# A change to a kernel

A Trainium2 kernel in Tile for eight cores. Each change is traced through the code before it is run; then its result is given, and at the end why.

## The reference

~~~python
import jax, jax.numpy as jnp
from jax import lax
import numpy as np
D_MODEL = 1024
BATCH = 1
SEQ = 2048
DEPTH = 1
D_MIX = D_MODEL
D_MLSTM = D_MIX // 2
D_CONV = D_MIX - D_MLSTM
N_MLSTM_HEADS = 4
HEAD_DIM = D_MLSTM // N_MLSTM_HEADS
N_CONV_GROUPS = 4
CONV_GROUP_DIM = D_CONV // N_CONV_GROUPS
CONV_WIDTH = 31
QK_CONV_WIDTH = 4
CHUNK = 128
D_FF = 4 * D_MODEL
EPS = 1e-6
D_IN_PROJ = 4 * D_MLSTM + 2 * N_MLSTM_HEADS + 2 * D_CONV
kernel_name = "hybrid_mlstm_conformerconv_sqrelu_sandwich"
def rms_norm(x, w):
    xf = x.astype(jnp.float32)
    y = xf * lax.rsqrt(jnp.mean(xf * xf, axis=-1, keepdims=True) + EPS)
    return (y * w.astype(jnp.float32)).astype(x.dtype)
def causal_depthwise_conv(x, w, b):
    width, ch = w.shape
    y = lax.conv_general_dilated(
        x, w[:, None, :].astype(x.dtype), window_strides=(1,), padding=((width - 1, 0),),
        dimension_numbers=("NWC", "WIO", "NWC"), feature_group_count=ch)
    return y + b.astype(x.dtype)
def mlstm_chunkwise(q, k, v, i_pre, f_pre):
    B, H, S, dh = q.shape
    nc = S // CHUNK
    def to_chunks(t):
        t = t.reshape((B, H, nc, CHUNK) + t.shape[3:])
        return jnp.moveaxis(t, 2, 0)
    q = q * (dh ** -0.5)
    log_f = jax.nn.log_sigmoid(f_pre)
    b_cum = jnp.cumsum(to_chunks(log_f), axis=-1)
    causal = jnp.tril(jnp.ones((CHUNK, CHUNK), dtype=bool))
    def step(carry, xs):
        C, n, m = carry
        qc, kc, vc, li, bc = xs
        inter = bc + m[..., None]
        D = bc[..., :, None] - bc[..., None, :] + li[..., None, :]
        D = jnp.where(causal, D, -jnp.inf)
        m_row = jnp.maximum(inter, jnp.max(D, axis=-1))
        w_inter = jnp.exp(inter - m_row)
        P = jnp.einsum("bhld,bhsd->bhls", qc, kc) * jnp.exp(D - m_row[..., None])
        num = w_inter[..., None] * jnp.einsum("bhld,bhde->bhle", qc, C) + jnp.einsum("bhls,bhse->bhle", P, vc)
        den = w_inter * jnp.einsum("bhld,bhd->bhl", qc, n) + jnp.sum(P, axis=-1)
        h = num / jnp.maximum(jnp.abs(den), jnp.exp(-m_row))[..., None]
        b_last = bc[..., -1]
        g = b_last[..., None] - bc + li
        m_new = jnp.maximum(b_last + m, jnp.max(g, axis=-1))
        decay = jnp.exp(b_last + m - m_new)
        wk = jnp.exp(g - m_new[..., None])[..., None] * kc
        C_new = decay[..., None, None] * C + jnp.einsum("bhsd,bhse->bhde", wk, vc)
        n_new = decay[..., None] * n + jnp.sum(wk, axis=-2)
        return (C_new, n_new, m_new), h
    init = (jnp.zeros((B, H, dh, dh), jnp.float32), jnp.zeros((B, H, dh), jnp.float32),
            jnp.zeros((B, H), jnp.float32))
    xs = (to_chunks(q), to_chunks(k), to_chunks(v), to_chunks(i_pre), b_cum)
    _, h = lax.scan(step, init, xs)
    return jnp.moveaxis(h, 0, 2).reshape(B, H, S, dh)
def setup_float32(seed: int = 0) -> dict:
    key = jax.random.key(0)
    ks = jax.random.split(key, 20)
    f32 = jnp.float32
    def gain(k, shape):
        return (1.0 + 0.1 * jax.random.normal(k, shape)).astype(f32)
    def dense(k, shape, fan_in):
        return (jax.random.normal(k, shape) * fan_in ** -0.5).astype(f32)
    f_bias = jnp.linspace(3.0, 6.0, N_MLSTM_HEADS)[None, :] + 0.1 * jax.random.normal(ks[4], (DEPTH, N_MLSTM_HEADS))
    i_bias = 0.1 * jax.random.normal(ks[5], (DEPTH, N_MLSTM_HEADS))
    return {
        "x": jax.random.normal(ks[0], (BATCH, SEQ, D_MODEL), f32),
        "pre_mix_norm_w": gain(ks[1], (DEPTH, D_MODEL)),
        "w_in": dense(ks[2], (DEPTH, D_MODEL, D_IN_PROJ), D_MODEL),
        "qk_conv_w": dense(ks[3], (DEPTH, QK_CONV_WIDTH, 2 * D_MLSTM), QK_CONV_WIDTH),
        "qk_conv_b": (0.02 * jax.random.normal(ks[6], (DEPTH, 2 * D_MLSTM))).astype(f32),
        "gate_bias": jnp.concatenate([i_bias, f_bias], axis=-1).astype(f32),
        "mlstm_norm_w": gain(ks[7], (DEPTH, D_MLSTM)),
        "conv_w": dense(ks[8], (DEPTH, CONV_WIDTH, D_CONV), CONV_WIDTH),
        "conv_b": (0.02 * jax.random.normal(ks[9], (DEPTH, D_CONV))).astype(f32),
        "conv_norm_w": gain(ks[10], (DEPTH, D_CONV)),
        "conv_norm_b": (0.02 * jax.random.normal(ks[11], (DEPTH, D_CONV))).astype(f32),
        "w_out": dense(ks[12], (DEPTH, D_MIX, D_MODEL), D_MIX),
        "post_mix_norm_w": gain(ks[13], (DEPTH, D_MODEL)),
        "pre_mlp_norm_w": gain(ks[14], (DEPTH, D_MODEL)),
        "w_ff1": dense(ks[15], (DEPTH, D_MODEL, D_FF), D_MODEL),
        "w_ff2": dense(ks[16], (DEPTH, D_FF, D_MODEL), D_FF),
        "post_mlp_norm_w": gain(ks[17], (DEPTH, D_MODEL)),
    }
def reference_float32(x, pre_mix_norm_w, w_in, qk_conv_w, qk_conv_b, gate_bias, mlstm_norm_w, conv_w, conv_b,
              conv_norm_w, conv_norm_b, w_out, post_mix_norm_w, pre_mlp_norm_w, w_ff1, w_ff2, post_mlp_norm_w):
    B, S, _ = x.shape
    H, dh = N_MLSTM_HEADS, HEAD_DIM
    for layer in range(DEPTH):
        h_in = rms_norm(x, pre_mix_norm_w[layer])
        proj = jnp.einsum("bsd,de->bse", h_in, w_in[layer])
        o1 = 2 * D_MLSTM
        o2 = o1 + D_MLSTM
        o3 = o2 + D_MLSTM
        o4 = o3 + 2 * H
        o5 = o4 + D_CONV
        qk_raw, v_raw, o_pre, gates, conv_val, conv_gate = (
            proj[..., :o1], proj[..., o1:o2], proj[..., o2:o3], proj[..., o3:o4], proj[..., o4:o5], proj[..., o5:])
        qk = jax.nn.silu(causal_depthwise_conv(qk_raw, qk_conv_w[layer], qk_conv_b[layer]))
        q, k = qk[..., :D_MLSTM], qk[..., D_MLSTM:]
        gates = gates.astype(jnp.float32) + gate_bias[layer].astype(jnp.float32)
        i_pre = jnp.transpose(gates[..., :H], (0, 2, 1))
        f_pre = jnp.transpose(gates[..., H:], (0, 2, 1))
        def heads(t):
            return jnp.transpose(t.reshape(B, S, H, dh), (0, 2, 1, 3)).astype(jnp.float32)
        h_tilde = mlstm_chunkwise(heads(q), heads(k), heads(v_raw), i_pre, f_pre)
        mu = jnp.mean(h_tilde, axis=-1, keepdims=True)
        var = jnp.mean(jnp.square(h_tilde - mu), axis=-1, keepdims=True)
        h_norm = (h_tilde - mu) * lax.rsqrt(var + EPS)
        h_norm = jnp.transpose(h_norm, (0, 2, 1, 3)).reshape(B, S, D_MLSTM)
        y_mlstm = (jax.nn.sigmoid(o_pre.astype(jnp.float32)) * h_norm
                   * mlstm_norm_w[layer].astype(jnp.float32)).astype(x.dtype)
        u = conv_val * jax.nn.sigmoid(conv_gate)
        u = causal_depthwise_conv(u, conv_w[layer], conv_b[layer])
        uf = u.astype(jnp.float32).reshape(B, S, N_CONV_GROUPS, CONV_GROUP_DIM)
        mu_c = jnp.mean(uf, axis=-1, keepdims=True)
        var_c = jnp.mean(jnp.square(uf - mu_c), axis=-1, keepdims=True)
        uf = ((uf - mu_c) * lax.rsqrt(var_c + EPS)).reshape(B, S, D_CONV)
        uf = uf * conv_norm_w[layer].astype(jnp.float32) + conv_norm_b[layer].astype(jnp.float32)
        y_conv = jax.nn.silu(uf).astype(x.dtype)
        y = jnp.einsum("bse,ed->bsd", jnp.concatenate([y_mlstm, y_conv], axis=-1), w_out[layer])
        x = x + rms_norm(y, post_mix_norm_w[layer])
        h2 = rms_norm(x, pre_mlp_norm_w[layer])
        a = jax.nn.relu(jnp.einsum("bsd,df->bsf", h2, w_ff1[layer]))
        m_out = jnp.einsum("bsf,fd->bsd", a * a, w_ff2[layer])
        x = x + rms_norm(m_out, post_mlp_norm_w[layer])
    return x
_drawn_inputs = setup_float32
def setup_float32(seed=0):
    import zlib
    import numpy as np
    out = dict(_drawn_inputs(seed))
    spreads = {}
    factors = {'qk_conv_b': 4.72, 'conv_norm_b': 4.86}
    for name, (base, spread) in spreads.items():
        noise = np.random.default_rng([zlib.crc32(name.encode()), seed]).standard_normal(out[name].shape)
        drawn = base * np.exp(spread * noise) if base else spread * noise
        out[name] = __import__('jax').numpy.asarray(drawn.astype(out[name].dtype))
    for name, factor in factors.items():
        out[name] = (out[name] * factor).astype(out[name].dtype)
    return out
def setup_inputs():
    return {k: jnp.asarray(v).astype(jnp.bfloat16) for k, v in setup_float32(0).items()}
def reference(**inputs):
    out = reference_float32(**{k: v.astype(jnp.float32) for k, v in inputs.items()})
    return jax.tree.map(lambda v: v.astype(jnp.bfloat16), out)
~~~

## The kernel

This version passes the check below. Parts that the changes do not touch are left out, as marked.

~~~python
import math
import numpy as np
import concourse.bass as bass
from concourse import mybir
from concourse.expressions import smax
from concourse.libnrt import PhysicalAddress
from concourse.replica_groups import get_dma_mask_from_physical, logical_to_physical_core_id
BF = mybir.dt.bfloat16
F32 = mybir.dt.float32
A = mybir.AluOpType
AF = mybir.ActivationFunctionType
ET = mybir.EngineType
EPS = 1e-6
GROUPS = [list(range(8))]
LNS = math.log(128.0 ** -0.5)
def input_shard_spec():
    return {}
def _bf16_table():
    t = np.zeros((128, 864), np.float32)
    t[:, 0:128] = np.eye(128)
    s = np.arange(128)
    t[:, 224:352] = np.where(s[:, None] > s[None, :], -1e30, 0.0)
    for h in range(4):
        for k in (h, 32 + h, 64 + h):
            t[k, 352 + 128 * h:352 + 128 * (h + 1)] = 1.0
    t[:, 128:192] = (s[:, None] % 64 == np.arange(64)[None, :])
    t[:, 192:224] = (s[:, None] % 32 == np.arange(32)[None, :])
    return t
def _rank_table():
    t = np.zeros((8, 128, 48), np.float32)
    for r in range(8):
        t[r, :, 0] = 1.0 if r > 0 else 0.0
        t[r, :, 8:16] = (np.arange(8) < r)[None, :]
        t[r, :, 16:24] = np.where(np.arange(8) < r, 0.0, -1e30)[None, :]
        for q in range(3):
            for h in range(4):
                t[r, 32 * q + h, 32 + 4 * q + h] = 1.0
        t[r, :, 24:28] = (np.arange(128)[:, None] == np.arange(4)[None, :])
    return t.reshape(8 * 128, 48)
def kernel(tc, ins, outs):
    nc = tc.nc
    out = outs[0]
    V, S, P, T = nc.vector, nc.scalar, nc.gpsimd, nc.tensor
# ... lines 44 to 57 left out
    ):
        sb = tc.alloc_tile_pool(name="act1", bufs=1)
        def mm(name, shape=(128, 512)):
            return pmm.tile(list(shape), F32, tag="mm", name=name)
        warm = cst.tile([128, 8], F32, name="warm")
        V.memset(warm[:], 0.0)
        S.activation(warm[:, 0:1], warm[:, 1:2], AF.Softplus)
        wz = wk.tile([128, 512], BF, tag="jk", bufs=2, name="wz")
        V.memset(wz[:], 0.0)
        cw = cst.tile([32, 512], BF, name="cw")
        V.memset(cw[:], 0.0)
        halfc = cst.tile([128, 8], F32, name="halfc")
        V.memset(halfc[:], -0.5)
        pid = nc.sync.partition_id()
        xt = [sb.tile([128, 1024], BF, name=f"x{j}") for j in range(2)]
        xh = sb.tile([32, 1024], BF, name="xh")
# ... lines 74 to 76 left out
        rt = cst.tile([128, 48], F32, name="rt")
        nc.sync.dma_start(out=rt[:], in_=rt_d[bass.ds(pid * 128, 128), :])
        bi = cst.tile([128, 224], BF, name="bi")
        P.dma_start(out=bi[:], in_=bt_d[:, 0:224])
        ident, eye2, eye32 = bi[:, 0:128], bi[:, 128:192], bi[:, 192:224]
        def vec(nm):
            src = ins[nm][0]
            return src.rearrange("t (k p) -> (t k) p", p=128) if nm == "qk_conv_w" else src.rearrange("(k p) -> k p", p=128)
        vra = cst.tile([48, 128], BF, name="vra")
        vrb = cst.tile([24, 128], BF, name="vrb")
        for nm, o, n in (("pre_mix_norm_w", 0, 8), ("qk_conv_b", 8, 8), ("qk_conv_w", 16, 32)):
            P.dma_start(out=vra[o:o + n, :], in_=vec(nm))
        P.dma_start(out=cw[0:31, :], in_=ins["conv_w"][0])
        wg = cst.tile([128, 8, 8], BF, name="wg")
        nc.sync.dma_start(out=wg[:], in_=w_in[:, :, 2048:2056])
        def wload(src):
            t = wts.tile([128, 8, 512] if src.shape[1] == 8 else [128, 4, 1024], BF, tag="w", name="w")
            nc.sync.dma_start(out=t[:], in_=src)
            return t
        w_k = wload(w_in[:, :, 512:1024])
        gb = cst.tile([4, 2], BF, name="gb")
        nc.sync.dma_start(out=gb[:], in_=ins["gate_bias"][0].rearrange("(g h) -> h g", g=2))
        bt = cst.tile([128, 640], BF, name="bt")
        nc.sync.dma_start(out=bt[:], in_=bt_d[:, 224:864])
        maskneg = bt[:, 0:128]
        def sel(h):
            return bt[:, 128 + 128 * h:256 + 128 * h]
# ... lines 104 to 106 left out
        w_q = wload(w_in[:, :, 0:512])
# ... lines 108 to 110 left out
        def pw_half(out_, in_, n=1):
            P.tensor_tensor(out_, in_, halfc[0:in_.shape[0], 0:n], A.pow)
        pwm = mm("pwm")
        for _ in range(10):
            T.matmul(pwm[:], wz[:, 0:128], wz[:], start=True, stop=True)
        hA = sb.tile([128, 5, 290], BF, name="hA")
        hB = sb.tile([128, 3, 290], BF, name="hB")
        def hT(k, a, b):
            return hA[:, k, a:b] if k < 5 else hB[:, k - 5, a:b]
        vt = cst.tile([128, 48], F32, name="vt")
        vt2 = cst.tile([128, 24], F32, name="vt2")
# ... lines 122 to 126 left out
        def pn_sq(i):
            t, p, _ = xs[i]
            ss = wk.tile([128, 2], F32, tag="ss", bufs=3, name="ss")
            jk = wk.tile([128, 512], BF, tag="jk", bufs=2, name="jk")
            jk2 = wk.tile([128, 512], BF, tag="jk2", bufs=1, name="jk2")
            S.activation(jk[0:p, :], t[:, 0:512], AF.Square, scale=1.0 / 32, accum_out=ss[0:p, 0:1])
            V.scalar_tensor_tensor(jk2[0:p, :], t[:, 512:1024], 1.0 / 1024, t[:, 512:1024], A.mult, A.mult, accum_out=ss[0:p, 1:2])
            ms = wk.tile([128, 2], F32, tag="ms", bufs=3, name="ms")
# ... lines 135 to 139 left out
        def pn_x(i):
            t, p, _ = xs[i]
            xq = wk.tile([128, 1024], BF, tag="xn", name="xq")
            V.tensor_scalar(xq[0:p, :], t[:], msq[i][0:p, 1:2], None, A.mult)
            xqs.append(xq)
        def pn_t(i):
            _, p, _ = xs[i]
            tp = ptp.tile([128, 5, 128], BF, tag="tp", name="tp")
            tq = pmm.tile([128, 3, 128], BF, tag="mm", name="tq")
            for k in range(8):
                dst = tp[:, k, 0:p] if k < 5 else tq[:, k - 5, 0:p]
                T.transpose(dst, xqs[i][0:p, 128 * k:128 * (k + 1)], bi[0:p, 0:p])
            tps.append((tp, tq))
        def pn_e(i):
            _, p, off = xs[i]
            for k in range(5, 8):
                S.activation(hB[:, k - 5, off:off + p], tps[i][1][:, k - 5, 0:p], AF.Copy, scale=pmw[:, k:k + 1])
            V.tensor_tensor(hA[:, :, off:off + p], tps[i][0][:, :, 0:p], pmw[:, 0:5].unsqueeze(2).to_broadcast([128, 5, p]), A.mult)
        pn_sq(0)
        pn_sq(1)
        pv = ptp.tile([128, 1024], BF, tag="tp", name="pv")
# ... lines 161 to 174 left out
        w2c = cst.tile([128, 16, 8], BF, name="w2c")
        S.activation(w2c[:], pw[:], AF.Copy, scale=0.5)
        WD = cst.tile([128, 16, 8, 32], BF, name="WD")
        def wd(g):
            P.tensor_tensor(WD[:, 4 * g:4 * g + 4].rearrange("p a b c -> p (a b) c"), eye32.unsqueeze(1).to_broadcast([128, 32, 32]),
                            w2c[:, 4 * g:4 * g + 4].rearrange("p a b -> p (a b)").unsqueeze(2).to_broadcast([128, 32, 32]), A.mult)
        I4 = rt[0:4, 24:28]
        S12 = rt[0:68, 32:44]
        gbf = cst.tile([4, 2], F32, name="gbf")
        gbn = cst.tile([4, 1], F32, name="gbn")
        zer = sb.tile([4, 256], F32, name="zer")
# ... lines 186 to 188 left out
        pay = sb.tile([128, 4, 130], BF, name="pay")
        P.memset(pay[:], 0.0)
        R = sb.tile([128, 256], BF, name="R")
        P.memset(R[:], 0.0)
        va = sb.tile([128, 2, 4, 130], BF, name="va")
        P.memset(va[:, :, :, 128:130], 1.0)
        u = sb.tile([128, 4, 290], BF, name="u")
        P.memset(u[:, :, 288:290], 0.0)
        US = sb.tile([128, 16, 266], BF, name="US")
        ones4 = cst.tile([4, 128], F32, name="ones4")
        P.memset(ones4[:], 1.0)
        lns = cst.tile([128, 1], F32, name="lns")
        P.memset(lns[:], LNS)
        def row(name, n=256):
            return sb.tile([4, n], F32, name=name)
# ... lines 204 to 211 left out
        stk = sb.tile([68, 256], F32, name="stk")
        P.memset(stk[:], 0.0)
        stk2 = sb.tile([68, 256], F32, name="stk2")
# ... lines 215 to 223 left out
        gpay = sb.tile([4, 2], F32, name="gpay")
        P.tensor_tensor(gpay[:, 0:1], mm_[:, 255:256], nb[:, 255:256], A.subtract)
        P.tensor_scalar(gpay[:, 1:2], nb[:, 255:256], -1.0, None, A.mult)
        gev = sb.tile([4, 8, 2], F32, name="gev")
        every = sb.tile([128, 8, 520], BF, name="every")
        r1, r2 = row("r1"), row("r2")
        hi, mi = sb.tile([4, 256], BF, name="hi"), sb.tile([4, 256], BF, name="mi")
# ... lines 231 to 237 left out
        def qk_mm(w, h, ch, eng):
            ps = mm("pqk")
            for k in range(8):
                T.matmul(ps[:, 0:259], w[:, k, 128 * h:128 * (h + 1)], hT(k, 29, 288), start=(k == 0), stop=(k == 7))
            z = wk.tile([128, 256], F32, tag="z", bufs=6, name="z")
            S.activation(z[:], ps[:, 0:256], AF.Identity, scale=qcw[:, ch:ch + 1], bias=qcb[:, ch:ch + 1])
            for j in range(1, 4):
                eng.scalar_tensor_tensor(z[:], ps[:, j:j + 256], qcw[:, 8 * j + ch:8 * j + ch + 1], z[:], A.mult, A.add)
            return z
        kT = sb.tile([128, 4, 256], BF, name="kT")
        qT = sb.tile([128, 4, 256], BF, name="qT")
        zk = [qk_mm(w_k, h, 4 + h, V) for h in range(4)]
        wd(0)
        for c in range(2):
            ps = mm("pv_")
            for k in range(8):
                T.matmul(ps[:], hT(k, 32 + 128 * c, 160 + 128 * c), w_v[:, k, :], start=(k == 0), stop=(k == 7))
            if c == 0:
                for h in range(2):
                    S.activation(kT[:, h, :], zk[h][:], AF.Silu)
            S.copy(va[:, c, :, 0:128], ps[:].rearrange("p (h e) -> p h e", h=4))
        for h in range(2, 4):
            S.activation(kT[:, h, :], zk[h][:], AF.Silu)
        pc = mm("pc")
        for c in range(2):
            T.matmul(pc[:, 8 * c:8 * c + 8], stk[0:36, 128 * c:128 * c + 128], S12[0:36, 0:8], start=True, stop=True)
        pv2 = ptp.tile([128, 1024], BF, tag="tp", name="pv2")
        T.transpose(pv2[:, 0:24], vrb[:], bi[0:24, 0:24])
        acol = sb.tile([128, 2, 8], F32, name="acol")
        V.tensor_copy(acol[:].rearrange("p a b -> p (a b)"), pc[:, 0:16])
        S.copy(vt2[:], pv2[:, 0:24])
        kw = sb.tile([128, 2, 4, 128], BF, name="kw")
        for c in range(2):
            tp = ptp.tile([128, 8, 128], BF, tag="tp", name="tpk")
            for h in range(4):
                T.transpose(tp[:, h, :], kT[:, h, 128 * c:128 * c + 128], ident)
            V.tensor_tensor(kw[:, c, :, :], tp[:, 0:4, :], acol[:, c, 4:8].unsqueeze(2).to_broadcast([128, 4, 128]), A.mult)
        zq = [qk_mm(w_q, h, h, V) for h in range(2)]
        for hp in range(2):
            ps = mm("pst")
            for h2 in range(2):
                h = 2 * hp + h2
                for c in range(2):
                    T.matmul(ps[:, 129 * h2:129 * h2 + 129], kw[:, c, h, :], va[:, c, h, 0:129], start=(c == 0), stop=(c == 1))
            S.copy(pay[:, 2 * hp:2 * hp + 2, 0:129], ps[:, 0:258].rearrange("p (h e) -> p h e", h=2))
        zq += [qk_mm(w_q, h, h, V) for h in range(2, 4)]
        for h in range(4):
            S.activation(qT[:, h, :], zq[h][:], AF.Silu)
        with tc.collective(replica_groups=GROUPS, shared_outs=[gev[:], every[:]], sems=2) as cc:
            i0 = cc.remote_dma_broadcast_einops(gev[:], gpay[:], remote_sem=cc.sems[0], repeat="R p f -> S p R f")
            i1 = cc.remote_dma_broadcast_einops(every[:], pay[:].rearrange("p h e -> p (h e)"), remote_sem=cc.sems[1], repeat="R p f -> S p R f")
            cc.wait_inc(cc.sems[0], i0, acquire=[gev[:]])
            wd(1)
            cc.wait_inc(cc.sems[1], i1, acquire=[every[:]])
        wd(2)
        wd(3)
        def vg(g):
            pga, pva = mm("pga"), mm("pva")
            for (ps, w) in ((pga, w_ga), (pva, w_va)):
                for k in range(8):
                    T.matmul(ps[:, 0:288], w[:, k, 128 * g:128 * (g + 1)], hT(k, 0, 288), start=(k == 0), stop=(k == 7))
            th = wk.tile([128, 288], BF, tag="th", name="th")
            S.activation(th[:], pga[:, 0:288], AF.Tanh, scale=0.5)
            V.scalar_tensor_tensor(u[:, g, 0:288], th[:], 1.0, pva[:, 0:288], A.add, A.mult)
        uD = nc.dram_tensor("u_shift", [2, 256, 290], BF)
        w_ou = [wload(w_out[:, :, 512 * i:512 * (i + 1)]) for i in range(2)]
        def shift(g):
            d = uD[g // 2]
            nc.sync.dma_start(out=d.rearrange("(g p) t -> p g t", p=128), in_=u[:, g:g + 2, :])
            for s in range(4):
                nc.sync.dma_start(out=US[32 * s:32 * s + 32, 4 * g:4 * g + 8, :], in_=d.rearrange("(k p) t -> p k t", p=32)[:, :, 8 * s:8 * s + 266])
        for g in range(2):
            vg(g)
        shift(0)
        pre, wl, suml, msk = (sb.tile([4, 8], F32, name=n) for n in ("pre", "wl", "suml", "msk"))
        Bv, Mv = gev[:, :, 1], gev[:, :, 0]
        z8 = cst.tile([4, 8], F32, name="z8")
        V.memset(z8[:], 0.0)
        V.tensor_tensor_scan(pre[:], Bv, z8[:], 0.0, A.add, A.add)
        V.tensor_tensor(msk[:], Bv, rt[0:4, 8:16], A.mult)
        pr = sb.tile([4, 2], F32, name="pr")
        V.tensor_reduce(pr[:, 0:1], msk[:], mybir.AxisListType.X, A.add)
        V.tensor_tensor(wl[:], Mv, pre[:], A.subtract)
        V.scalar_tensor_tensor(wl[:], wl[:], pr[:, 0:1], rt[0:4, 16:24], A.add, A.add)
        V.tensor_reduce(pr[:, 1:2], wl[:], mybir.AxisListType.X, A.max)
        V.tensor_tensor(pr[:, 1:2], pr[:, 1:2], pr[:, 0:1], A.max)
        wexp = sb.tile([4, 8], F32, name="wexp")
        V.tensor_scalar(suml[:], wl[:], pr[:, 1:2], None, A.subtract)
        mt = row("mt")
        al, be, em = stk2[0:4, :], stk2[32:36, :], stk2[64:68, :]
        t1, t2, t3 = r1, r2, sw
        V.tensor_scalar(mt[:], mm_[:], pr[:, 1:2], None, A.max)
        V.tensor_tensor(t1[:], mm_[:], mt[:], A.subtract)
        V.tensor_scalar(t3[:], mt[:], pr[:, 1:2], None, A.subtract)
        V.tensor_tensor(t2[:], nb[:], mt[:], A.subtract)
        V.tensor_scalar(t2[:], t2[:], 80.0, None, A.min)
        for g in range(2, 4):
            vg(g)
        shift(2)
        gate_t = cst.tile([1, 8], BF, name="gate_t")
        nc.sync.dma_start(out=gate_t[:], in_=every[0:1, 7, 0:8])
        xr = cst.tile([128, 4, 512], BF, name="xr")
        wpost = cst.tile([128, 512], BF, name="wpost")
        wpost2 = cst.tile([128, 512], BF, name="wpost2")
        for h in range(2):
            nc.sync.dma_start(out=xr[64 * h:64 * h + 64, :, :], in_=x[0, bass.ds(pid * 256, 256), 512 * h:512 * h + 512].rearrange("(t p) f -> p t f", p=64))
            nc.sync.dma_start(out=wpost[64 * h:64 * h + 64, :], in_=ins["post_mix_norm_w"][0:1, 512 * h:512 * h + 512].to_broadcast([64, 512]))
            nc.sync.dma_start(out=wpost2[64 * h:64 * h + 64, :], in_=ins["post_mlp_norm_w"][0:1, 512 * h:512 * h + 512].to_broadcast([64, 512]))
        w_1 = [wload(w1v[:, :, 512 * i:512 * (i + 1)]) for i in range(8)]
        w_2 = [wload(w2v[:, 4 * i:4 * i + 4, :]) for i in range(8)]
        S.activation(wexp[:], suml[:], AF.Exp)
        S.activation(al, t1[:], AF.Exp, bias=lns[0:4, :])
        S.activation(be, t3[:], AF.Exp, scale=-1.0, bias=lns[0:4, :])
        S.activation(em, t2[:], AF.Exp)
        wdg = sb.tile([4, 8, 4], F32, name="wdg")
        V.tensor_tensor(wdg[:], wexp[:].unsqueeze(2).to_broadcast([4, 8, 4]), I4.unsqueeze(1).to_broadcast([4, 8, 4]), A.mult)
        EE = []
        for h in range(4):
            pe = mm("pe")
            T.matmul(pe[:, 0:256], sel(h), R[:, 0:256], start=True, stop=False)
            T.matmul(pe[:, 0:128], ident, maskneg, start=False, stop=True)
            T.matmul(pe[:, 256:384], sel(h), R[:, 128:256], start=True, stop=False)
            T.matmul(pe[:, 256:384], ident, maskneg, start=False, stop=True)
            E = sb.tile([128, 384], BF, name=f"E{h}")
            S.activation(E[:, 0:256], pe[:, 0:256], AF.Exp, bias=acol[:, 0, h:h + 1])
            S.activation(E[:, 256:384], pe[:, 256:384], AF.Exp, bias=acol[:, 1, h:h + 1])
            EE.append(E)
        pc2 = mm("pc2")
        T.matmul(pc2[:, 24:56], ones4[:], wdg[:].rearrange("p a b -> p (a b)"), start=True, stop=True)
        for c in range(2):
            T.matmul(pc2[:, 12 * c:12 * c + 12], stk2[:, 128 * c:128 * c + 128], S12[:], start=True, stop=True)
        abe = sb.tile([128, 64], F32, name="abe")
        V.tensor_copy(abe[:, 0:56], pc2[:, 0:56])
        def abc(c, i, h=0, n=1):
            return abe[:, 12 * c + 4 * i + h:12 * c + 4 * i + h + n]
        EP = []
        for h in range(4):
            ps = mm("psc")
            T.matmul(ps[:, 0:256], kT[:, h, 0:128], qT[:, h, :], start=True, stop=True)
            T.matmul(ps[:, 256:384], kT[:, h, 128:256], qT[:, h, 128:256], start=True, stop=True)
            V.tensor_tensor(EE[h][:], ps[:, 0:384], EE[h][:], A.mult)
            EP.append(EE[h])
        for h in range(4):
            for r in range(7):
                o = i = every[:, r, 130 * h:130 * h + 130]
                wc = abe[:, 24 + 4 * r + h:25 + 4 * r + h]
                if h == 3 or (h == 1 and r % 2):
                    S.activation(o, i, AF.Copy, scale=wc)
                else:
                    V.tensor_scalar(o, i, wc, None, A.mult)
        tho = sb.tile([128, 2, 512], BF, name="tho")
        def ogate(c):
            ps = mm("po")
            for k in range(8):
                T.matmul(ps[:], hT(k, 32 + 128 * c, 160 + 128 * c), w_o[:, k, :], start=(k == 0), stop=(k == 7))
            S.activation(tho[:, c, :], ps[:], AF.Tanh, scale=0.5)
        cvb = sb.tile([128, 4, 256], BF, name="cvb")
        def dconv(g):
            ps = mm("pcv", (128, 256))
            for j in range(8):
                for b in range(4):
                    T.matmul(ps[32 * b:32 * b + 32, :], WD[:, 4 * g + b, j, :], US[:, 4 * g + b, 2 + j:258 + j], start=(j == 0), stop=(j == 7), tile_position=(0, 32 * b))
            S.activation(cvb[:, g, :], ps[:], AF.Identity, bias=cbv[:, g:g + 1])
        def cvtr(c, tp):
            for g in range(4):
                T.transpose(tp[:, 4 * c + g, :], cvb[:, g, 128 * c:128 * c + 128], ident)
        yT = cst.tile([128, 8, 256], BF, name="yT")
        def conv_stats(ps):
            st = wk.tile([128, 4, 6], F32, tag="cst_", name="st")
            mv = wk.tile([128, 4, 2], F32, tag="cmv_", name="mv")
            for g in range(4):
                V.bn_stats(st[:, g, :], ps[:, g, :])
            for g in range(4):
                V.bn_aggr(mv[:, g, :], st[:, g, :])
            rs = wk.tile([128, 12], F32, tag="rs", name="rs")
            V.tensor_scalar(rs[:, 0:4], mv[:, :, 1], EPS, None, A.add)
            pw_half(rs[:, 4:8], rs[:, 0:4], 4)
            return ps, mv, rs
        def conv_apply(ps, mv, rs):
            V.scalar_tensor_tensor(rs[:, 8:12], mv[:, :, 0], -1.0, rs[:, 4:8], A.mult, A.mult)
            zc = wk.tile([128, 512], BF, tag="zc", name="zc")
            for g in range(4):
                S.activation(zc[:, 128 * g:128 * g + 128], ps[:, g, :], AF.Identity, scale=rs[:, 4 + g:5 + g], bias=rs[:, 8 + g:9 + g])
            return zc
        def conv_out(c, zc):
            tp = ptp.tile([128, 8, 128], BF, tag="tp", name="tpc")
            for g in range(4):
                T.transpose(tp[:, g, :], zc[:, 128 * g:128 * g + 128], ident)
            for g in range(4):
                S.activation(yT[:, 4 + g, 128 * c:128 * c + 128], tp[:, g, :], AF.Silu, bias=cnb[:, g:g + 1], scale=cnw[:, g:g + 1])
        for g in range(2):
            dconv(g)
        Cin = sb.tile([128, 4, 130], BF, name="Cin")
        for hp in range(2):
            pci = mm("pci")
            for r in range(7):
                T.matmul(pci[:, 0:260], ident, every[:, r, 260 * hp:260 * hp + 260], start=(r == 0), stop=(r == 6))
            V.tensor_copy(Cin[:, 2 * hp:2 * hp + 2, :].rearrange("p b e -> p (b e)"), pci[:, 0:260])
        num = sb.tile([128, 2, 4, 130], F32, name="num")
        for h in range(4):
            pin, pit = mm("pin", (128, 2, 130)), mm("pit", (128, 2, 130))
            T.matmul(pit[:, 0, 0:129], EP[h][:, 0:128], va[:, 0, h, 0:129], start=True, stop=True)
            T.matmul(pit[:, 1, 0:129], EP[h][:, 128:256], va[:, 0, h, 0:129], start=True, stop=False)
            T.matmul(pit[:, 1, 0:129], EP[h][:, 256:384], va[:, 1, h, 0:129], start=False, stop=True)
            for c in range(2):
                T.matmul(pin[:, c, 0:129], qT[:, h, 128 * c:128 * c + 128], Cin[:, h, 0:129], start=True, stop=True)
            for c in range(2):
                tmp = wk.tile([128, 130], F32, tag="tmp", bufs=4, name="tmp")
                S.activation(tmp[:, 0:129], pin[:, c, 0:129], AF.Copy, scale=abc(c, 1, h))
                V.scalar_tensor_tensor(num[:, c, h, 0:129], pit[:, c, 0:129], abc(c, 0, h), tmp[:, 0:129], A.mult, A.add)
        for g in range(2, 4):
            dconv(g)
        ptv = ptp.tile([128, 8, 128], BF, tag="tp", name="ptv")
        cvtr(0, ptv)
        cvtr(1, ptv)
        ptv0, ptv1 = ptv[:, 0:4, :], ptv[:, 4:8, :]
        ogate(0)
        def head_stats(c):
            st = wk.tile([128, 4, 6], F32, tag="cst_", name="st2")
            mv = wk.tile([128, 4, 2], F32, tag="cmv_", name="mv2")
            for h in range(4):
                V.bn_stats(st[:, h, :], num[:, c, h, 0:128])
            dn = wk.tile([128, 4], F32, tag="dn", name="dn")
            V.scalar_tensor_tensor(dn[:], num[:, c, :, 128], -1.0, num[:, c, :, 128], A.mult, A.max)
            for h in range(4):
                V.bn_aggr(mv[:, h, :], st[:, h, :])
            V.tensor_tensor(dn[:], dn[:], abc(c, 2, 0, 4), A.max)
            V.reciprocal(dn[:], dn[:])
            v2 = wk.tile([128, 16], F32, tag="vr2", name="v2")
            V.tensor_tensor(v2[:, 0:4], dn[:], dn[:], A.mult)
            V.tensor_tensor(v2[:, 0:4], v2[:, 0:4], mv[:, :, 1], A.mult)
            V.tensor_scalar(v2[:, 0:4], v2[:, 0:4], EPS, None, A.add)
            pw_half(v2[:, 4:8], v2[:, 0:4], 4)
            return mv, dn, v2
        def head_apply(c, mv, dn, v2):
            V.tensor_tensor(v2[:, 8:12], v2[:, 4:8], dn[:], A.mult)
            V.scalar_tensor_tensor(v2[:, 12:16], mv[:, :, 0], -1.0, v2[:, 8:12], A.mult, A.mult)
            hn = wk.tile([128, 512], BF, tag="hn", name="hn")
            for h in range(4):
                if h % 2:
                    V.tensor_scalar(hn[:, 128 * h:128 * h + 128], num[:, c, h, 0:128], v2[:, 8 + h:9 + h], v2[:, 12 + h:13 + h], A.mult, A.add)
                else:
                    S.activation(hn[:, 128 * h:128 * h + 128], num[:, c, h, 0:128], AF.Identity, scale=v2[:, 8 + h:9 + h], bias=v2[:, 12 + h:13 + h])
            return hn
        def head_gate(c, hn):
            ym = wk.tile([128, 512], BF, tag="ym", bufs=1, name="ym")
            V.scalar_tensor_tensor(ym[:], tho[:, c, :], 1.0, hn[:], A.add, A.mult)
            return ym
        def head_out(c, ym):
            tp = ptp.tile([128, 8, 128], BF, tag="tp", name="tpy")
            for h in range(4):
                T.transpose(tp[:, h, :], ym[:, 128 * h:128 * h + 128], ident)
            V.scalar_tensor_tensor(yT[:, 0:4, 128 * c:128 * c + 128], tp[:, 0:4, :], 0.5, mlw.unsqueeze(2).to_broadcast([128, 4, 128]), A.mult, A.mult)
        x1 = [cst.tile([128, 512], BF, name=f"x1_{t}") for t in range(4)]
        h2T = cst.tile([128, 8, 256], BF, name="h2T")
        pairm = cst.tile([128, 2, 64], F32, name="pairm")
        P.tensor_copy(pairm[:], eye2.unsqueeze(1).to_broadcast([128, 2, 64]))
        ssx = cst.tile([128, 4], F32, name="ssx")
        def pair_sum(ss, n=1):
            pp = ptp.tile([128, 512], F32, tag="tp", name="pp")
            T.matmul(pp[:, 0:n], pairm[:].rearrange("p a b -> p (a b)"), ss, start=True, stop=True)
            return pp[:, 0:n]
        def wout_mm(t, ps, ks):
            for k in ks:
                for i in range(2):
                    T.matmul(ps[64 * i:64 * i + 64, :], yT[:, k, 64 * t:64 * t + 64], w_ou[i][:, k, :], start=(k == 0), stop=(k == 7), tile_position=(0, 64 * i))
        def post_a(ps):
            ss = wk.tile([128, 1], F32, tag="ssp", bufs=3, name="ssp")
            jk = wk.tile([128, 512], BF, tag="jk", bufs=2, name="jkp")
            S.activation(jk[:], ps[:], AF.Square, scale=1.0 / 32, accum_out=ss[:])
            return ss
        def wout_post(t, ps, ss):
            pp = pair_sum(ss[:])
            ms = wk.tile([128, 2], F32, tag="ms", bufs=3, name="msp")
            V.tensor_scalar(ms[:, 0:1], pp, EPS, None, A.add)
            pw_half(ms[:, 1:2], ms[:, 0:1])
            tt = wk.tile([128, 512], BF, tag="tt", name="tt")
            V.scalar_tensor_tensor(tt[:], ps[:], ms[:, 1:2], wpost[:], A.mult, A.mult)
            V.tensor_tensor(x1[t][:], tt[:], xr[:, t, :], A.add)
            jk = wk.tile([128, 512], BF, tag="jk", bufs=2, name="jkx")
            S.activation(jk[:], x1[t][:], AF.Square, scale=1.0 / 32, accum_out=ssx[:, t:t + 1])
        def wout_tr(t):
            tp = ptp.tile([128, 4, 2, 64], BF, tag="tp", name="tp2")
            for k in range(4):
                T.transpose(tp[:, k].rearrange("p a b -> p (a b)"), x1[t][:, 128 * k:128 * (k + 1)], ident)
            V.tensor_tensor(h2T[:, :, 64 * t:64 * t + 64].rearrange("p (h k) t -> p h k t", h=2), tp[:].rearrange("p k h t -> p h k t"),
                            pmlp.rearrange("p (h k) -> p h k", h=2).unsqueeze(3).to_broadcast([128, 2, 4, 64]), A.mult)
        hs0 = head_stats(0)
        hs1 = head_stats(1)
        hn0 = head_apply(0, *hs0)
        ym0 = head_gate(0, hn0)
        cs0 = conv_stats(ptv0)
        head_out(0, ym0)
        ogate(1)
        hn1 = head_apply(1, *hs1)
        ym1 = head_gate(1, hn1)
        zc0 = conv_apply(*cs0)
        po = [mm("pwo") for _ in range(4)]
        so = [None] * 4
        order = (0, 1, 2, 3, 4, 5, 6, 7)
        cs1 = conv_stats(ptv1)
        wout_mm(0, po[0], order[:4])
        head_out(1, ym1)
        wout_mm(1, po[1], order[:4])
        conv_out(0, zc0)
        zc1 = conv_apply(*cs1)
        wout_mm(2, po[2], order[:4])
        wout_mm(3, po[3], order[:4])
        wout_mm(0, po[0], order[4:])
        so[0] = post_a(po[0])
        conv_out(1, zc1)
        wout_mm(1, po[1], order[4:])
        so[1] = post_a(po[1])
        wout_post(0, po[0], so[0])
        wout_mm(2, po[2], order[4:])
        so[2] = post_a(po[2])
        wout_post(1, po[1], so[1])
        wout_mm(3, po[3], order[4:])
        so[3] = post_a(po[3])
        wout_tr(0)
        wout_post(2, po[2], so[2])
        wout_tr(1)
        sb.release()
        sb = tc.alloc_tile_pool(name="act2", bufs=1, reuse_waits="tile")
        a2T = sb.tile([128, 32, 256], BF, name="a2T")
        def ff1(f, c0, n):
            ps = mm("pf")
            for k in range(8):
                T.matmul(ps[:, 0:n], w_1[f // 4][:, k, 128 * (f % 4):128 * (f % 4) + 128], h2T[:, k, c0:c0 + n], start=(k == 0), stop=(k == 7))
            rl = wk.tile([128, 256], BF, tag="rl", bufs=3, name="rl")
            S.activation(rl[:, 0:n], ps[:, 0:n], AF.Relu)
            V.tensor_tensor(a2T[:, f, c0:c0 + n], rl[:, 0:n], rl[:, 0:n], A.mult)
        for f in range(8):
            ff1(f, 0, 128)
            if f == 0:
                wout_post(3, po[3], so[3])
            if f == 3:
                wout_tr(2)
# ... lines 576 to 579 left out
        r2 = cst.tile([128, 4], F32, name="r2sq")
        r4 = cst.tile([128, 4], F32, name="r4")
# ... lines 582 to 588 left out
        land = sb.tile([128, 4, 8, 512], BF, name="land")
        fins = [sb.tile([128, 512], BF, name=f"fin{t}") for t in range(4)]
        def ff2_mm(t, ps, fs):
            for f in fs:
                for i in range(2):
                    T.matmul(ps[64 * i:64 * i + 64, :], a2T[:, f, 64 * t:64 * t + 64], w_2[f // 4][:, f % 4, 512 * i:512 * i + 512], start=(f == 0), stop=(f == 31), tile_position=(0, 64 * i))
        def ff2_post(t, ps, ss):
            pp = pair_sum(ss[:])
            q = wk.tile([128, 8], F32, tag="nq", name="nq")
# ... lines 598 to 606 left out
            tt = wk.tile([128, 512], BF, tag="tt", name="tt2")
# ... lines 608 to 619 left out
        with tc.collective(replica_groups=GROUPS, shared_outs=[land[:]], sems=4) as cc:
            for arm in tc.SwitchCoreId([ET.Pool], n=128):
# ... lines 622 to 629 left out
                else:
                    cc.wait_entry_barrier(synchronizes=[land[:]])
                    tot = 0
                    for rr in range(1, 8):
                        p2 = logical_to_physical_core_id(base + rr, arm.node_id_4, trn_type="TRN2")
                        tot += bin(get_dma_mask_from_physical(p2, pd)).count("1")
                    for t in range(4):
                        for h in range(2):
                            P.dma_start(out=ov[h, t, :, 0, :], in_=fins[t][64 * h:64 * h + 64, :])
                        cc.wait_inc(cc.sems[t], tot, acquire=[land[:, t]])
                        for h in range(2):
                            P.dma_start(out=ov[h, t, :, 1:8, :], in_=land[64 * h:64 * h + 64, t, 1:8, :])
        sb.release()
def _np_bf16(a):
    import ml_dtypes
    return a.astype(ml_dtypes.bfloat16)
~~~

## The check

Each version is built for the chip and then run in the instruction-level simulator with its race detector on. The run must end, and the outputs must be finite and agree with the reference within bounds. A version can fail by a data race, a semaphore race, a deadlock, NaN or inf, wrong values, a read of memory that it has not written, or a refusal by the build. The simulator fills memory that was never written with NaN and refuses most reads of bytes that still belong to an earlier tile. Tile gives a tile its slot at its first write; tiles of one tag take their slots in the order in which the code first writes them, while other ready work may be reordered; a deadlock over slots is found when the kernel is built.

## Change 1, to the kernel above

~~~diff
--- before.py
+++ after.py
@@ -12,7 +12,7 @@
 ET = mybir.EngineType
 EPS = 1e-6
 GROUPS = [list(range(8))]
-LNS = math.log(128.0 ** -0.5)
+LNS = math.log(0.5 * 128.0 ** -0.5)
 def input_shard_spec():
     return {}
 def _bf16_table():
@@ -266,31 +266,6 @@
         acol = sb.tile([128, 2, 8], F32, name="acol")
         V.tensor_copy(acol[:].rearrange("p a b -> p (a b)"), pc[:, 0:16])
         S.copy(vt2[:], pv2[:, 0:24])
-        kw = sb.tile([128, 2, 4, 128], BF, name="kw")
-        for c in range(2):
-            tp = ptp.tile([128, 8, 128], BF, tag="tp", name="tpk")
-            for h in range(4):
-                T.transpose(tp[:, h, :], kT[:, h, 128 * c:128 * c + 128], ident)
-            V.tensor_tensor(kw[:, c, :, :], tp[:, 0:4, :], acol[:, c, 4:8].unsqueeze(2).to_broadcast([128, 4, 128]), A.mult)
-        zq = [qk_mm(w_q, h, h, V) for h in range(2)]
-        for hp in range(2):
-            ps = mm("pst")
-            for h2 in range(2):
-                h = 2 * hp + h2
-                for c in range(2):
-                    T.matmul(ps[:, 129 * h2:129 * h2 + 129], kw[:, c, h, :], va[:, c, h, 0:129], start=(c == 0), stop=(c == 1))
-            S.copy(pay[:, 2 * hp:2 * hp + 2, 0:129], ps[:, 0:258].rearrange("p (h e) -> p h e", h=2))
-        zq += [qk_mm(w_q, h, h, V) for h in range(2, 4)]
-        for h in range(4):
-            S.activation(qT[:, h, :], zq[h][:], AF.Silu)
-        with tc.collective(replica_groups=GROUPS, shared_outs=[gev[:], every[:]], sems=2) as cc:
-            i0 = cc.remote_dma_broadcast_einops(gev[:], gpay[:], remote_sem=cc.sems[0], repeat="R p f -> S p R f")
-            i1 = cc.remote_dma_broadcast_einops(every[:], pay[:].rearrange("p h e -> p (h e)"), remote_sem=cc.sems[1], repeat="R p f -> S p R f")
-            cc.wait_inc(cc.sems[0], i0, acquire=[gev[:]])
-            wd(1)
-            cc.wait_inc(cc.sems[1], i1, acquire=[every[:]])
-        wd(2)
-        wd(3)
         def vg(g):
             pga, pva = mm("pga"), mm("pva")
             for (ps, w) in ((pga, w_ga), (pva, w_va)):
@@ -306,9 +281,33 @@
             nc.sync.dma_start(out=d.rearrange("(g p) t -> p g t", p=128), in_=u[:, g:g + 2, :])
             for s in range(4):
                 nc.sync.dma_start(out=US[32 * s:32 * s + 32, 4 * g:4 * g + 8, :], in_=d.rearrange("(k p) t -> p k t", p=32)[:, :, 8 * s:8 * s + 266])
-        for g in range(2):
+        vg(0)
+        kw = sb.tile([128, 2, 4, 128], BF, name="kw")
+        for c in range(2):
+            tp = ptp.tile([128, 8, 128], BF, tag="tp", name="tpk")
+            for h in range(4):
+                T.transpose(tp[:, h, :], kT[:, h, 128 * c:128 * c + 128], ident)
+            V.tensor_tensor(kw[:, c, :, :], tp[:, 0:4, :], acol[:, c, 4:8].unsqueeze(2).to_broadcast([128, 4, 128]), A.mult)
+        vg(1)
+        shift(0)
+        for hp in range(2):
+            ps = mm("pst")
+            for h2 in range(2):
+                h = 2 * hp + h2
+                for c in range(2):
+                    T.matmul(ps[:, 129 * h2:129 * h2 + 129], kw[:, c, h, :], va[:, c, h, 0:129], start=(c == 0), stop=(c == 1))
+            S.copy(pay[:, 2 * hp:2 * hp + 2, 0:129], ps[:, 0:258].rearrange("p (h e) -> p h e", h=2))
+        with tc.collective(replica_groups=GROUPS, shared_outs=[gev[:], every[:]], sems=2) as cc:
+            i0 = cc.remote_dma_broadcast_einops(gev[:], gpay[:], remote_sem=cc.sems[0], repeat="R p f -> S p R f")
+            i1 = cc.remote_dma_broadcast_einops(every[:], pay[:].rearrange("p h e -> p (h e)"), remote_sem=cc.sems[1], repeat="R p f -> S p R f")
+            cc.wait_inc(cc.sems[0], i0, acquire=[gev[:]])
+            wd(1)
+            cc.wait_inc(cc.sems[1], i1, acquire=[every[:]])
+        wd(2)
+        wd(3)
+        for g in range(2, 4):
             vg(g)
-        shift(0)
+        shift(2)
         pre, wl, suml, msk = (sb.tile([4, 8], F32, name=n) for n in ("pre", "wl", "suml", "msk"))
         Bv, Mv = gev[:, :, 1], gev[:, :, 0]
         z8 = cst.tile([4, 8], F32, name="z8")
@@ -331,9 +330,41 @@
         V.tensor_scalar(t3[:], mt[:], pr[:, 1:2], None, A.subtract)
         V.tensor_tensor(t2[:], nb[:], mt[:], A.subtract)
         V.tensor_scalar(t2[:], t2[:], 80.0, None, A.min)
-        for g in range(2, 4):
-            vg(g)
-        shift(2)
+        S.activation(wexp[:], suml[:], AF.Exp)
+        S.activation(al, t1[:], AF.Exp, bias=lns[0:4, :])
+        S.activation(be, t3[:], AF.Exp, scale=-1.0, bias=lns[0:4, :])
+        S.activation(em, t2[:], AF.Exp)
+        wdg = sb.tile([4, 8, 4], F32, name="wdg")
+        V.tensor_tensor(wdg[:], wexp[:].unsqueeze(2).to_broadcast([4, 8, 4]), I4.unsqueeze(1).to_broadcast([4, 8, 4]), A.mult)
+        def q_tile(h):
+            z = qk_mm(w_q, h, h, V)
+            tq = wk.tile([128, 256], F32, tag="tq", name="tq")
+            S.activation(tq[:], z[:], AF.Tanh, scale=0.5)
+            if h < 3:
+                P.tensor_tensor(tq[:], tq[:], z[:], A.mult)
+                P.tensor_tensor(qT[:, h, :], tq[:], z[:], A.add)
+            else:
+                V.scalar_tensor_tensor(qT[:, h, :], tq[:], 1.0, z[:], A.add, A.mult)
+        q_tile(0)
+        pc2 = mm("pc2")
+        T.matmul(pc2[:, 24:56], ones4[:], wdg[:].rearrange("p a b -> p (a b)"), start=True, stop=True)
+        for c in range(2):
+            T.matmul(pc2[:, 12 * c:12 * c + 12], stk2[:, 128 * c:128 * c + 128], S12[:], start=True, stop=True)
+        abe = sb.tile([128, 64], F32, name="abe")
+        V.tensor_copy(abe[:, 0:56], pc2[:, 0:56])
+        def abc(c, i, h=0, n=1):
+            return abe[:, 12 * c + 4 * i + h:12 * c + 4 * i + h + n]
+        q_tile(1)
+        for h in range(4):
+            for r in range(7):
+                o = i = every[:, r, 130 * h:130 * h + 130]
+                wc = abe[:, 24 + 4 * r + h:25 + 4 * r + h]
+                if h == 3 or (h == 1 and r % 2):
+                    S.activation(o, i, AF.Copy, scale=wc)
+                else:
+                    V.tensor_scalar(o, i, wc, None, A.mult)
+        q_tile(2)
+        q_tile(3)
         gate_t = cst.tile([1, 8], BF, name="gate_t")
         nc.sync.dma_start(out=gate_t[:], in_=every[0:1, 7, 0:8])
         xr = cst.tile([128, 4, 512], BF, name="xr")
@@ -345,12 +376,6 @@
             nc.sync.dma_start(out=wpost2[64 * h:64 * h + 64, :], in_=ins["post_mlp_norm_w"][0:1, 512 * h:512 * h + 512].to_broadcast([64, 512]))
         w_1 = [wload(w1v[:, :, 512 * i:512 * (i + 1)]) for i in range(8)]
         w_2 = [wload(w2v[:, 4 * i:4 * i + 4, :]) for i in range(8)]
-        S.activation(wexp[:], suml[:], AF.Exp)
-        S.activation(al, t1[:], AF.Exp, bias=lns[0:4, :])
-        S.activation(be, t3[:], AF.Exp, scale=-1.0, bias=lns[0:4, :])
-        S.activation(em, t2[:], AF.Exp)
-        wdg = sb.tile([4, 8, 4], F32, name="wdg")
-        V.tensor_tensor(wdg[:], wexp[:].unsqueeze(2).to_broadcast([4, 8, 4]), I4.unsqueeze(1).to_broadcast([4, 8, 4]), A.mult)
         EE = []
         for h in range(4):
             pe = mm("pe")
@@ -362,14 +387,6 @@
             S.activation(E[:, 0:256], pe[:, 0:256], AF.Exp, bias=acol[:, 0, h:h + 1])
             S.activation(E[:, 256:384], pe[:, 256:384], AF.Exp, bias=acol[:, 1, h:h + 1])
             EE.append(E)
-        pc2 = mm("pc2")
-        T.matmul(pc2[:, 24:56], ones4[:], wdg[:].rearrange("p a b -> p (a b)"), start=True, stop=True)
-        for c in range(2):
-            T.matmul(pc2[:, 12 * c:12 * c + 12], stk2[:, 128 * c:128 * c + 128], S12[:], start=True, stop=True)
-        abe = sb.tile([128, 64], F32, name="abe")
-        V.tensor_copy(abe[:, 0:56], pc2[:, 0:56])
-        def abc(c, i, h=0, n=1):
-            return abe[:, 12 * c + 4 * i + h:12 * c + 4 * i + h + n]
         EP = []
         for h in range(4):
             ps = mm("psc")
@@ -377,14 +394,6 @@
             T.matmul(ps[:, 256:384], kT[:, h, 128:256], qT[:, h, 128:256], start=True, stop=True)
             V.tensor_tensor(EE[h][:], ps[:, 0:384], EE[h][:], A.mult)
             EP.append(EE[h])
-        for h in range(4):
-            for r in range(7):
-                o = i = every[:, r, 130 * h:130 * h + 130]
-                wc = abe[:, 24 + 4 * r + h:25 + 4 * r + h]
-                if h == 3 or (h == 1 and r % 2):
-                    S.activation(o, i, AF.Copy, scale=wc)
-                else:
-                    V.tensor_scalar(o, i, wc, None, A.mult)
         tho = sb.tile([128, 2, 512], BF, name="tho")
         def ogate(c):
             ps = mm("po")
@@ -425,8 +434,6 @@
                 T.transpose(tp[:, g, :], zc[:, 128 * g:128 * g + 128], ident)
             for g in range(4):
                 S.activation(yT[:, 4 + g, 128 * c:128 * c + 128], tp[:, g, :], AF.Silu, bias=cnb[:, g:g + 1], scale=cnw[:, g:g + 1])
-        for g in range(2):
-            dconv(g)
         Cin = sb.tile([128, 4, 130], BF, name="Cin")
         for hp in range(2):
             pci = mm("pci")
@@ -445,13 +452,6 @@
                 tmp = wk.tile([128, 130], F32, tag="tmp", bufs=4, name="tmp")
                 S.activation(tmp[:, 0:129], pin[:, c, 0:129], AF.Copy, scale=abc(c, 1, h))
                 V.scalar_tensor_tensor(num[:, c, h, 0:129], pit[:, c, 0:129], abc(c, 0, h), tmp[:, 0:129], A.mult, A.add)
-        for g in range(2, 4):
-            dconv(g)
-        ptv = ptp.tile([128, 8, 128], BF, tag="tp", name="ptv")
-        cvtr(0, ptv)
-        cvtr(1, ptv)
-        ptv0, ptv1 = ptv[:, 0:4, :], ptv[:, 4:8, :]
-        ogate(0)
         def head_stats(c):
             st = wk.tile([128, 4, 6], F32, tag="cst_", name="st2")
             mv = wk.tile([128, 4, 2], F32, tag="cmv_", name="mv2")
@@ -524,35 +524,42 @@
                             pmlp.rearrange("p (h k) -> p h k", h=2).unsqueeze(3).to_broadcast([128, 2, 4, 64]), A.mult)
         hs0 = head_stats(0)
         hs1 = head_stats(1)
+        for g in range(4):
+            dconv(g)
+        ogate(0)
+        ptv = ptp.tile([128, 8, 128], BF, tag="tp", name="ptv")
+        cvtr(0, ptv)
+        cvtr(1, ptv)
+        ptv0, ptv1 = ptv[:, 0:4, :], ptv[:, 4:8, :]
         hn0 = head_apply(0, *hs0)
+        hn1 = head_apply(1, *hs1)
+        cs0 = conv_stats(ptv0)
         ym0 = head_gate(0, hn0)
-        cs0 = conv_stats(ptv0)
+        zc0 = conv_apply(*cs0)
+        ogate(1)
+        cs1 = conv_stats(ptv1)
         head_out(0, ym0)
-        ogate(1)
-        hn1 = head_apply(1, *hs1)
+        po = [mm("pwo") for _ in range(2)]
+        so = [None] * 4
+        wout_mm(0, po[0], range(4))
+        conv_out(0, zc0)
+        wout_mm(1, po[1], range(4))
         ym1 = head_gate(1, hn1)
-        zc0 = conv_apply(*cs0)
-        po = [mm("pwo") for _ in range(4)]
-        so = [None] * 4
-        order = (0, 1, 2, 3, 4, 5, 6, 7)
-        cs1 = conv_stats(ptv1)
-        wout_mm(0, po[0], order[:4])
+        zc1 = conv_apply(*cs1)
         head_out(1, ym1)
-        wout_mm(1, po[1], order[:4])
-        conv_out(0, zc0)
-        zc1 = conv_apply(*cs1)
-        wout_mm(2, po[2], order[:4])
-        wout_mm(3, po[3], order[:4])
-        wout_mm(0, po[0], order[4:])
+        wout_mm(0, po[0], range(4, 8))
         so[0] = post_a(po[0])
+        wout_mm(1, po[1], range(4, 8))
+        so[1] = post_a(po[1])
         conv_out(1, zc1)
-        wout_mm(1, po[1], order[4:])
-        so[1] = post_a(po[1])
+        po += [mm("pwo") for _ in range(2)]
+        wout_mm(2, po[2], range(4))
         wout_post(0, po[0], so[0])
-        wout_mm(2, po[2], order[4:])
+        wout_mm(3, po[3], range(4))
+        wout_post(1, po[1], so[1])
+        wout_mm(2, po[2], range(4, 8))
         so[2] = post_a(po[2])
-        wout_post(1, po[1], so[1])
-        wout_mm(3, po[3], order[4:])
+        wout_mm(3, po[3], range(4, 8))
         so[3] = post_a(po[3])
         wout_tr(0)
         wout_post(2, po[2], so[2])
~~~

### Trace

1. Hunks, in the diff's order.
   - `LNS` becomes `math.log(0.5 * 128.0 ** -0.5)`; it feeds the `lns` bias tile.
   - The block `kw`, `zq`, `pay`, qT Silu, collective, `wd(1..3)` is removed from its place.
   - `vg(0)`, `kw`, `vg(1)`, `shift(0)`, `pst`, the collective, `wd(1..3)`, `vg(2..3)`, `shift(2)` are put after `w_ou`. Tags `mm`, `tp`, `th`; buffers `u`, `uD`, `US`, `gev`, `every`.
   - The four `Exp` and `wdg` move up. `q_tile` is new (tags `z` and new `tq`, buffer `qT`). `pc2`, `abe`, `abc` and the scaling of `every` move between the q tiles.
   - `dconv`, `ogate(0)` and `ptv` move after `head_stats`; `hn1` moves earlier; `po` is made in two pairs; `order` is gone.

2. Does halving inside `LNS` match the new q? On h = 0..2 Pool forms `tq*z`, then `+ z`; on h = 3 DVE forms `(tq+1)*z`. With `tq = tanh(z/2)` both equal `2*silu(z)`, because sigmoid(z) = (1+tanh(z/2))/2. So qT is doubled.
   Readers of qT are `psc` (into EP, then `pit`) and `pin`. `num` is `pit*abc(c,0) + (pin*abc(c,1))`. abc index 0 is `al`, index 1 is `be`; both carry `bias=lns[0:4, :]`, so each term gets exactly one factor 0.5. Column 128 of `num` is the denominator and is scaled the same way. `em` is `S.activation(em, t2[:], AF.Exp)` with no `lns`, and it is compared with the true denominator. `pay` is built from `kw` and `va`, with no q in it. The factor cancels everywhere. Rows left out (204 to 237) could use `LNS`, but q's scale enters once per term already through `al` and `be`, so a second use would have been wrong before.

3. Are the operands of `q_tile` legal? `z` and `tq` are wk tiles in SBUF, `qT` is in SBUF. The Trainium skill states that GpSimd has no PSUM access; no Pool operand here is in PSUM, since `qk_mm` is called with `V` for the `ps` reads. ACT reads `z` and writes `tq` in fp32. All start at partition 0, so the DVE instruction on h = 3 has both SBUF inputs in one quadrant. Pool's in-place `tq` is elementwise on equal addresses, and the second Pool operation reads on each core only partitions which that core wrote. Nothing illegal shows.

4. Slots of `z` and `tq`. `z` has bufs=6: zk takes 0..3, q0 and q1 take 4 and 5, q2 and q3 reuse slots of zk[0] and zk[1]. Those are released by the Silu into kT, written far earlier. A `tq` is released by its own h's last operation; with even one slot q1's tanh follows q0's Pool add, which waits on nothing later. No cycle.

5. Who writes before each moved read?
   - `kw` reads kT, acol, ident: all written above it.
   - `vg(0)` reads w_ga, w_va and hT; these loads (108 to 110) and hT precede.
   - `shift(0)` reads u[:, 0:2] after vg(0) and vg(1), with columns 288:290 set by the memset. `shift(2)` reads u[:, 2:4] after vg(2), vg(3).
   - `pst` reads kw and va: both above.
   - The collective sends `gpay` and `pay` after both `S.copy` into pay.
   - `pre`, `wl` and the rest read gev after `acquire=[gev[:]]`.
   - The scaling of `every` reads abe, written just above by `V.tensor_copy(abe[:, 0:56], ...)`, and every, acquired.
   - `gate_t` reads slot r = 7 of every; scaling covers r = 0..6, so there is no overlap.
   - `psc` reads qT after q_tile(3). `pci` reads every after scaling.
   All hold.

6. Could `pc2` between q tiles lock up the `mm` tag? `pc2` gets its slot at its first write, which needs `wdg`, then `wexp`, then gev, then the peers' sends. Then q1..q3 come after it in tag order. The collective needs pay only, which needs kw, va and the `pst` tiles, all earlier in tag order. No core's send depends on q. PE may sit idle, but no cycle closes.

7. Does `w_q`, now read after `wload` of `w_ou`, close a cycle over tag `w`? Suppose `w_ou` needs w_q's slot. Then it waits for q_tile(3). q_tile needs hT, w_q, `mm`, `z`, `tq`, and through tag order gev. None of these needs w_ou, nor the shift DMAs behind it on the sync queue: `US` is first read by dconv. vg(0..3) read w_ga and w_va, loaded before. So w_ou gets its slot in the end. `w_1` comes after q_tile(3) in code. The count of slots is left out, yet the argument does not need it.

8. PSUM and wk tags at the end. The order in `tp` is ptv, tpy, tpc, tpy, tpc, pp.
   ptv is last read by `zc1 = conv_apply(*cs1)`. Before that point tpy(0) and tpc(0) need another slot; earlier code had tpy(0), tpy(1) and tpc(0) there, so demand falls. Do those two wait on ptv's release? tpy(0) needs ym0, tpc(0) needs zc0; neither needs ptv freed.
   `cmv_` order is hs0, hs1, cs0, cs1. Both head_apply calls come before cs0, and zc0 before cs1, so at most two are live, freed by earlier code.
   `hn`: hn0 and hn1 are now both made before head_gate(0). With two slots this is plain. With one, hn1 waits for head_gate(0), which is written after it. `ym` bufs=1: ym1 follows head_out(0) in code.
   `ssp` bufs=3: so0, so1, then wout_post(0) and wout_post(1), then so2, so3; at most two are live.

9. wout by hand. t=0: k 0..3 read yT[:, 0:4, 0:64], from head_out(0). t=1: columns 64:128, head_out(0). k 4..7 for t=0 and 1: conv_out(0), written before. t=2 and 3: columns 128:256, head_out(1) before k 0..3 and conv_out(1) before k 4..7. `start=(k == 0)` falls in the first half and `stop=(k == 7)` in the second; each po has its own tile, and two live tiles do not share a bank, so one group's first matmul does not clear another's bits. `so[3]` and `po[3]` are used later in ff1, both defined.

10. PSUM bank conflicts: `ptv` is 8*128*2 = 2048 bytes, one bank. ACT (conv_apply(cs0)) and DVE (conv_stats(ptv1)) both read it. The Trainium skill warns that even read with read collides; Tile serializes two engines on the same bank of one tensor. No race.

11. dconv and ogate moves: WD is complete after wd(0..3); US after both shifts; `cvb` is read by cvtr after all four dconv. `ogate(1)` writes tho[:,1], read by ym1 later. `order` has no remaining printed use; lines 576 to 579 are left out.

12. Space: `tq` adds 1 KiB per slot in wk. The total cannot be formed, because pool sizes are left out; growth is small.

13. Weighing. No printed line yields a fault. The riskiest new access is the doubled qT with Pool's fp32-to-bf16 write, closed by `al` and `be` both taking `bias=lns[0:4, :]`. The riskiest ordering is `pc2` among the q tiles on tag `mm`, closed because the collective's inputs are all earlier. Remaining doubt is slot cycles or space behind the left-out pool lines. The forecast is a pass.

Verdict before the run: it passes the check (chance of passing: 83 in 100).

### Result

The version passed the check.

## Why change 1 passed

A near version gave wrong values:

~~~text
AssertionError: relative error 2.633539e-01 > 2e-2
assert 0.2633539141653177 < 0.02
~~~

From that version to this one (the hunks that bear on the fault; 3 others are left out):

~~~diff
--- before.py
+++ after.py
@@ -331,7 +331,39 @@
         V.tensor_tensor(t2[:], nb[:], mt[:], A.subtract)
         V.tensor_scalar(t2[:], t2[:], 80.0, None, A.min)
-        zq = [qk_mm(w_q, h, h, V) for h in range(4)]
+        S.activation(wexp[:], suml[:], AF.Exp)
+        S.activation(al, t1[:], AF.Exp, bias=lns[0:4, :])
+        S.activation(be, t3[:], AF.Exp, scale=-1.0, bias=lns[0:4, :])
+        S.activation(em, t2[:], AF.Exp)
+        wdg = sb.tile([4, 8, 4], F32, name="wdg")
+        V.tensor_tensor(wdg[:], wexp[:].unsqueeze(2).to_broadcast([4, 8, 4]), I4.unsqueeze(1).to_broadcast([4, 8, 4]), A.mult)
+        def q_tile(h):
+            z = qk_mm(w_q, h, h, V)
+            tq = wk.tile([128, 256], F32, tag="tq", name="tq")
+            S.activation(tq[:], z[:], AF.Tanh, scale=0.5)
+            if h < 3:
+                P.tensor_tensor(tq[:], tq[:], z[:], A.mult)
+                P.tensor_tensor(qT[:, h, :], tq[:], z[:], A.add)
+            else:
+                V.scalar_tensor_tensor(qT[:, h, :], tq[:], 1.0, z[:], A.add, A.mult)
+        q_tile(0)
+        pc2 = mm("pc2")
+        T.matmul(pc2[:, 24:56], ones4[:], wdg[:].rearrange("p a b -> p (a b)"), start=True, stop=True)
+        for c in range(2):
+            T.matmul(pc2[:, 12 * c:12 * c + 12], stk2[:, 128 * c:128 * c + 128], S12[:], start=True, stop=True)
+        abe = sb.tile([128, 64], F32, name="abe")
+        V.tensor_copy(abe[:, 0:56], pc2[:, 0:56])
+        def abc(c, i, h=0, n=1):
+            return abe[:, 12 * c + 4 * i + h:12 * c + 4 * i + h + n]
+        q_tile(1)
         for h in range(4):
-            S.activation(qT[:, h, :], zq[h][:], AF.Silu)
+            for r in range(7):
+                o = i = every[:, r, 130 * h:130 * h + 130]
+                wc = abe[:, 24 + 4 * r + h:25 + 4 * r + h]
+                if h == 3 or (h == 1 and r % 2):
+                    S.activation(o, i, AF.Copy, scale=wc)
+                else:
+                    V.tensor_scalar(o, i, wc, None, A.mult)
+        q_tile(2)
+        q_tile(3)
         gate_t = cst.tile([1, 8], BF, name="gate_t")
         nc.sync.dma_start(out=gate_t[:], in_=every[0:1, 7, 0:8])
@@ -362,19 +388,4 @@
             S.activation(E[:, 256:384], pe[:, 256:384], AF.Exp, bias=acol[:, 1, h:h + 1])
             EE.append(E)
-        pc2 = mm("pc2")
-        T.matmul(pc2[:, 24:56], ones4[:], wdg[:].rearrange("p a b -> p (a b)"), start=True, stop=True)
-        for c in range(2):
-            T.matmul(pc2[:, 12 * c:12 * c + 12], stk2[:, 128 * c:128 * c + 128], S12[:], start=True, stop=True)
-        abe = sb.tile([128, 64], F32, name="abe")
-        V.tensor_copy(abe[:, 0:56], pc2[:, 0:56])
-        def abc(c, i, h=0, n=1):
-            return abe[:, 12 * c + 4 * i + h:12 * c + 4 * i + h + n]
-            for r in range(7):
-                o = i = every[:, r, 130 * h:130 * h + 130]
-                wc = abe[:, 24 + 4 * r + h:25 + 4 * r + h]
-                if h == 3 or (h == 1 and r % 2):
-                    S.activation(o, i, AF.Copy, scale=wc)
-                else:
-                    V.tensor_scalar(o, i, wc, None, A.mult)
         EP = []
         for h in range(4):
~~~

The result holds because `every` is scaled before `pci` sums it. `pci` adds slots r = 0 to 6 with the plain `ident` matrix, so the weight of each earlier rank must already be inside `every`. `wl` carries 0 or -1e30 from `rt[0:4, 16:24]`, so ranks that do not precede this one get weight 0. The line that applies this is `wc = abe[:, 24 + 4 * r + h:25 + 4 * r + h]` with the two writes below it, now under `for h in range(4):` between `q_tile(1)` and `q_tile(2)`.

In the near version `for r in range(7):` stands directly under `return abe[...]`, at the depth of the body of `abc`. Its own `for h in range(4):` is missing, so the loop is dead code inside `abc` and issues nothing. `every` reaches `pci` unscaled: every core adds slots 0 to 6 with weight 1; on cores 0 to 6 its own slot is among them, and on cores 0 to 5 so are later ranks. All values stay finite, which fits `relative error 2.633539e-01 > 2e-2`; that this loss alone gives that number is likely, not run.

The other printed lines are not a second fault if the near version still has the old `LNS`, whose line is not printed there: `Silu` with the old `LNS` gives the same product as doubled q with 0.5 in `LNS`. The deciding rule comes from the code: statements after `return` never execute.

On a chip. No chip run of this version is shown, and a pass in the simulator leaves that open.

The trace in hindsight. The forecast was right. Step 5 decided it, with "pci reads every after scaling" and "scaling covers r = 0..6", together with step 2, where the factor 0.5 cancels.

One statement in step 6 is false: "The collective needs pay only". It also sends `gpay[:]` through `i0`; `gpay` is written earlier, so the conclusion stands. The byte counts recount correctly: `ptv` is 8*128*2 = 2048, and `tq` is 256*4 = 1024 per slot.

Steps 8 and 12 leaned on slot counts and pool lines left out. The pass settles those doubts for build and simulator. Step 13 named the doubled qT as riskiest and did not name the scaling loop.

To carry over. When a change moves a loop that scales a buffer in place, check that the loop still stands at the depth where it executes, outside any helper's body after `return`, and that it covers every slot which the later unweighted sum reads.
